# A change to a kernel

A Trainium2 kernel in Tile for eight cores. Each change is traced through the code before it is run; then its result is given, and at the end why.

## The inputs

From the reference program:

~~~python
D_MODEL = 2048
BATCH = 1
SEQ = 256
DEPTH = 2
RMS_EPS = 1e-6
GLA_WIDTH = D_MODEL // 2
GLA_HEADS = 4
GLA_KEY_WIDTH = GLA_WIDTH // 2
GLA_DK = GLA_KEY_WIDTH // GLA_HEADS
GLA_DV = GLA_WIDTH // GLA_HEADS
GLA_GATE_RANK = 16
GLA_GATE_TAU = 16.0
GLA_CHUNK = 64
GLA_SPLITS = (GLA_KEY_WIDTH, GLA_KEY_WIDTH, GLA_WIDTH, GLA_WIDTH, GLA_GATE_RANK)
GLA_COLS = sum(GLA_SPLITS)
RWKV_WIDTH = D_MODEL - GLA_WIDTH
RWKV_HEAD = 64
RWKV_HEADS = RWKV_WIDTH // RWKV_HEAD
RWKV_DECAY_LORA = max(32, int(round(1.8 * RWKV_WIDTH ** 0.5 / 32)) * 32)
RWKV_AAA_LORA = max(32, int(round(1.8 * RWKV_WIDTH ** 0.5 / 32)) * 32)
RWKV_GATE_LORA = max(32, int(round(0.6 * RWKV_WIDTH ** 0.8 / 32)) * 32)
RWKV_SPLITS = (RWKV_WIDTH, RWKV_WIDTH, RWKV_WIDTH, RWKV_DECAY_LORA, RWKV_AAA_LORA, RWKV_GATE_LORA)
RWKV_COLS = sum(RWKV_SPLITS)
RWKV_LN_EPS = RWKV_HEAD * 1e-5
MIX_IN_COLS = GLA_COLS + RWKV_COLS
MOBA_HEADS = 16
MOBA_HD = D_MODEL // MOBA_HEADS
MOBA_BLOCK = 256
~~~

The reference program's inputs, by name, type and shape, before any split over the cores:

~~~text
x: bfloat16 [1, 256, 2048]
norm_mix: bfloat16 [2, 2048]
norm_ffn: bfloat16 [2, 2048]
norm_final: bfloat16 [2048]
mix_in_w: bfloat16 [1, 2048, 6448]
gla_gate_w2: bfloat16 [1, 16, 512]
gla_gate_b: bfloat16 [1, 512]
gla_norm: bfloat16 [1, 256]
rwkv_mu: bfloat16 [1, 3360]
rwkv_w0: bfloat16 [1, 1024]
rwkv_w2: bfloat16 [1, 64, 1024]
rwkv_a0: bfloat16 [1, 1024]
rwkv_a2: bfloat16 [1, 64, 1024]
rwkv_g2: bfloat16 [1, 160, 1024]
rwkv_k_k: bfloat16 [1, 1024]
rwkv_k_a: bfloat16 [1, 1024]
rwkv_r_k: bfloat16 [1, 16, 64]
rwkv_ln_w: bfloat16 [1, 1024]
rwkv_ln_b: bfloat16 [1, 1024]
mix_out_w: bfloat16 [1, 2048, 2048]
attn_qkv_w: bfloat16 [1, 2048, 6144]
attn_out_w: bfloat16 [1, 2048, 2048]
ffn_gate_w: bfloat16 [2, 2048, 5632]
ffn_up_w: bfloat16 [2, 2048, 5632]
ffn_down_w: bfloat16 [2, 5632, 2048]
~~~

## The kernel

This version passes the check below. Parts that the changes do not touch are left out, as marked.

~~~python
import math
import numpy as np
from concourse import mybir
import concourse.bass as bass
AX = ("core_a", "core_b", "hbm")
BF = mybir.dt.bfloat16
F32 = mybir.dt.float32
U16 = mybir.dt.uint16
I32 = mybir.dt.int32
ACT = mybir.ActivationFunctionType
OP = mybir.AluOpType
XY = mybir.AxisListType
PE = mybir.EngineType.PE
ORD = {PE, mybir.EngineType.DVE, mybir.EngineType.Activation}
G8 = [list(range(8))]
KAPPA = -0.6065306597126334
K2 = 0.5 * KAPPA
SYNC = mybir.DependencyInfo(mybir.DependencyClass.Sync, mybir.DependencyReason.DATA)
NOSYNC = mybir.DependencyInfo(mybir.DependencyClass.NoSync, mybir.DependencyReason.DATA)
def input_shard_spec():
    col = (None, None, AX)
    return {
        "mix_in_w": col, "mix_out_w": col, "attn_out_w": col,
        "ffn_gate_w": col, "ffn_up_w": col, "ffn_down_w": (None, AX, None),
        "norm_ffn": (None, AX), "norm_final": (AX,),
        "rwkv_w0": (None, AX), "rwkv_a0": (None, AX), "rwkv_k_k": (None, AX), "rwkv_k_a": (None, AX),
        "rwkv_ln_w": (None, AX), "rwkv_ln_b": (None, AX), "rwkv_r_k": (None, AX, None),
        "rwkv_w2": col, "rwkv_a2": col, "rwkv_g2": col,
        "gla_gate_w2": (None, None, ("core_a", "core_b")), "gla_gate_b": (None, ("core_a", "core_b")),
        "gla_norm": (None, "hbm"),
    }
EARLY = ("dl", "twa", "sqk", "th", "km", "rn", "kn", "am", "E2", "fk", "sg")
MERGE = ("n2", "d20", "d21", "d30", "d31", "dl00", "dl01", "dl10", "dl11", "X00", "X01", "X10", "X11")
def const_tables():
# ... lines 35 to 39 left out
    def blk(b):
        return (i[:, None] // b == i[None, :] // b).astype(np.float32)
# ... lines 42 to 50 left out
    D = (s - (t + 128)).astype(np.float32)
    M = np.where(D <= 0, 0.0, -1e30).astype(np.float32)
# ... lines 53 to 59 left out
def kernel(tc, ins, outs):
# ... lines 61 to 67 left out
    pid = nc.partition_id()
    V, S, T, GP = nc.vector, nc.scalar, nc.tensor, nc.gpsimd
    dma = nc.sync.dma_start
    NCB = cb_np.shape[1]
    with tc.sbuf_pool(name="wp", bufs=1) as wp, tc.sbuf_pool(name="sb", bufs=1) as sb, \
# ... lines 73 to 76 left out
        def ov(h, region, shape, dt, name):
            n = int(np.prod(shape[1:])) * (4 if dt == F32 else 2)
            o = bump.get((h, region), 6688 if region == "m" else 0)
            bump[(h, region)] = o + (n + 31) // 32 * 32
            return (mx0, mx1)[h].tile(shape, dt, name=name, offset=o)
        later_tiles = {}
        def lt(h, shape, dt, name):
            if (h, name) not in later_tiles:
                later_tiles[(h, name)] = ov(h, "l", shape, dt, f"{name}_l{h}")
            return later_tiles[(h, name)]
        def pt(name, bank):
            return psp.tile([128, 512], F32, name=name, tag=f"{bank}_{half[0]}")
        def ptb(name, bank):
            return psp.tile([128, 8, 128], BF, name=name, tag=f"{bank}_{half[0]}")
        def mm(out, lhsT, rhs, start=True, stop=True):
            return T.matmul(out, lhsT, rhs, start=start, stop=stop)
        def rsqrt_mean(y, ss, n, eps, nm):
            t = sb.tile([128, 2], F32, name="nt_" + nm)
            V.tensor_scalar(t[:, 0:1], ss, 0.5 / n, 0.5 * eps, OP.mult, OP.add)
            V.tensor_scalar(y.bitcast(I32), t[:, 0:1].bitcast(I32), -0.5, 1597463007.0 - 2.0 ** 22, OP.mult, OP.add)
            for _ in range(2):
                V.scalar_tensor_tensor(t[:, 1:2], y, t[:, 0:1], y, OP.mult, OP.mult)
                V.scalar_tensor_tensor(y, t[:, 1:2], 1.5, y, OP.subtract, OP.mult)
        g2 = nc.gpsimd.dma_start
        idt = sb.tile([128, 128], BF, name="idt")
        pr0 = sb.tile([16, 128], BF, name="pr0")
        x_sb = [sb.tile([128, 2048], BF, name=f"x_sb{h}", tag=f"t1{h}") for h in range(2)]
        wm = wp.tile([128, 16, 806], BF, name="wm", tag="w_a")
        def ld_wm(a, b):
            dma(out=wm[:, a:b, :], in_=ins["mix_in_w"][0, a * 128:b * 128, :].rearrange("(k p) c -> p k c", p=128))
        q2 = nc.scalar.dma_start
        pr = sb.tile([12, 128], BF, name="pr")
# ... lines 109 to 119 left out
        ident = idt[:]
        lw2 = sb.tile([128, 5, 128], BF, name="lw2")
# ... lines 122 to 128 left out
        cb = sb.tile([128, NCB], BF, name="cb")
# ... lines 130 to 132 left out
        pr2 = sb.tile([6, 128], BF, name="pr2")
        dma(out=pr2[0:2, :], in_=ins["norm_mix"][1, bass.ds(pid * 256, 256)].rearrange("(k p) -> k p", p=128))
        dma(out=pr2[2:6, :], in_=ins["norm_ffn"][:, :].rearrange("l (k p) -> (l k) p", p=128))
        fb = sb.tile([128, 640], BF, name="fb")
# ... lines 137 to 140 left out
        def wdma(out, in_, gate=None):
            i = dma(out=out, in_=in_)
            if gate:
                tc.add_manual_dep(i.ins, pins[gate].ins.name, SYNC, reason="gate")
            n = 3 if len(flight) < 20 else 2
            if len(flight) >= 3:
                tc.add_manual_dep(i.ins, flight[-n].ins.name, SYNC, reason="throttle")
            elif flight_gate:
                tc.add_manual_dep(i.ins, flight_gate[0].ins.name, SYNC, reason="gate")
            flight.append(i)
        flight_gate = []
        wmo = wp.tile([128, 16, 256], BF, name="wmo", tag="w_o")
        wg, wu, wd = [None, None], [None, None], [None, None]
        def load_mo():
            for c in range(4):
                wdma(wmo[:, 4 * c:4 * c + 4, :], ins["mix_out_w"][0, c * 512:(c + 1) * 512, :].rearrange("(k p) c -> p k c", p=128))
        def load_gu(l):
            wg[l] = [wp.tile([128, 2, 704], BF, name=f"wg{l}{c}", tag=f"w_g{c}") for c in range(8)]
            wu[l] = [wp.tile([128, 2, 704], BF, name=f"wu{l}{c}", tag=f"w_u{c}") for c in range(8)]
            for c in range(8):
                wdma(wg[l][c][:], ins["ffn_gate_w"][l, c * 256:(c + 1) * 256, :].rearrange("(k p) c -> p k c", p=128))
                wdma(wu[l][c][:], ins["ffn_up_w"][l, c * 256:(c + 1) * 256, :].rearrange("(k p) c -> p k c", p=128))
        def load_dn(l):
            wd[l] = wp.tile([128, 6, 2048], BF, name=f"wd{l}", tag="w_a")
            for k in range(5):
                wdma(wd[l][:, k, :], ins["ffn_down_w"][l, k * 128:(k + 1) * 128, :], (("qk1", "ff00")[1 - l]) if k == 0 else None)
            wdma(wd[l][0:64, 5, :], ins["ffn_down_w"][l, 640:704, :])
        half[0] = 0
        S.preload_act_table_set("exp_and_others")
        p0 = ptb("p0", "b")
        T.transpose(p0[:, 0, 0:16], pr0[:, :], ident[0:16, 0:16])
        pb0 = sb.tile([128, 16], BF, name="pb0")
        V.tensor_copy(pb0[:], p0[:, 0, 0:16])
        hres = [sb.tile([128, 2, 128], F32, name=f"hres{h}") for h in range(2)]
        Pgb = wp.tile([128, 2, 8, 806], BF, name="Pgb", tag="w_p")
        Pg = [Pgb[:, h, :, :] for h in range(2)]
        xgb = sb.tile([128, 2, 16, 128], BF, name="xgb", tag="t2")
        pps, sss, pk_ = {}, {}, {}
        def x_tr(h, c):
            half[0] = h
            p = ptb(f"xt{h}{c}", f"c{c}")
            for k in range(8):
                T.transpose(p[:, k, :], x_sb[h][:, (8 * c + k) * 128:(8 * c + k + 1) * 128], ident)
            for a in (0, 4):
                k = 8 * c + a
                V.tensor_tensor(xgb[:, h, k:k + 4, :], p[:, a:a + 4, :], pb0[:, k:k + 4].unsqueeze(2).to_broadcast([128, 4, 128]), OP.mult)
        def x_ss(h):
            ss = sss[h] = sb.tile([128, 2], F32, name=f"ssx{h}")
            sq = (mx0, mx1)[h].tile([128, 2048], BF, name=f"sqx{h}", offset=2048)
            S.activation(sq[:], x_sb[h][:], ACT.Square, accum_out=ss[:, 0:1])
            rsqrt_mean(ss[:, 1:2], ss[:, 0:1], 2048, 1e-6, f"x{h}")
            half[0] = h
            pps[h] = [pt(f"pp{h}{j}", "bg"[j]) for j in range(2)]
        def proj_k(h, k):
            for j in range(2):
                i = mm(pps[h][j][:, 0:403], xgb[:, h, k, :], wm[:, k, j * 403:(j + 1) * 403], k == 0, k == 15)
                if j == 0:
                    pk_[h, k] = i
        def proj_send(h):
            ss, pp = sss[h], pps[h]
            po = (mx0, mx1)[h].tile([128, 806], BF, name=f"po{h}", offset=6144)
            S.activation(po[:, 0:403], pp[0][:, 0:403], ACT.Copy, scale=ss[:, 1:2])
            i = V.tensor_scalar(po[:, 403:806], pp[1][:, 0:403], ss[:, 1:2], None, OP.mult)
            if h == 0:
                flight_gate.append(i)
            with tc.collective(replica_groups=G8, shared_outs=[Pg[h]], sems=1, stream=f"s{h}") as cc:
                i = cc.remote_dma_broadcast_einops(Pg[h], po[:], remote_sem=cc.sems[0], repeat="R p f -> S p R f")
                cc.wait_inc(cc.sems[0], i, acquire=[Pg[h]])
        def own_x(h):
            half[0] = h
            p = ptb(f"xr{h}", "g")
            for c in range(2):
                T.transpose(p[:, c, :], x_sb[h][:, bass.ds(pid * 256 + c * 128, 128)], ident)
            S.copy(hres[h][:], p[:, 0:2, :])
            if h == 0:
                T.transpose(p[:, 2, 0:6], pr2[:, :], ident[0:6, 0:6])
                V.tensor_copy(pf[:, 0:5], p[:, 2, 0:5])
                V.tensor_copy(pf[:, 17:18], p[:, 2, 5:6])
        x_ss(0)
        x_ss(1)
        with tc.manual_schedule(engines={PE}):
# ... lines 222 to 232 left out
            for k in range(2):
                proj_k(1, k)
            T.transpose(psw[:, 0, 0:12], pr[:, :], ident[0:12, 0:12])
            for k in range(2, 16):
                proj_k(1, k)
# ... lines 238 to 241 left out
        pf = sb.tile([128, 28], F32, name="pf")
        V.tensor_copy(pf[:, 5:17], psw[:, 0, 0:12])
        V.tensor_scalar(pf[:, 18:20], pf[:, 11:13], 0.5, None, OP.mult)
        V.tensor_scalar(pf[:, 20:21], pf[:, 14:15], 0.5, None, OP.mult)
        V.tensor_scalar(pf[:, 21:22], pf[:, 14:15], -0.5, 1.0, OP.mult, OP.add)
        V.memset(pf[:, 22:23], 10.0 * math.log(2.0))
        V.memset(pf[:, 23:24], -K2)
        V.memset(pf[:, 24:25], K2)
        V.memset(pf[:, 25:26], -0.5)
        V.memset(pf[:, 26:27], 0.5)
        V.memset(pf[:, 27:28], 64e-5)
        gc16 = sb.tile([128, 2], F32, name="gc16")
        V.memset(gc16[:, 0:1], -1.0 / 16)
        V.memset(gc16[:, 1:2], 1.0 / 16)
        rkb = sb.tile([128, 2], BF, name="rkb")
        V.tensor_scalar(rkb[:], cb[:, C_HM:C_HM + 2], pf[:, 15:16], None, OP.mult)
        ones_t = sb.tile([128, 128], F32, name="ones_t")
        V.memset(ones_t[:], 1.0)
        ones_f = ones_t[:]
        m4 = cb[:, C_M4:C_M4 + 512].bitcast(U16)
        m8 = cb[:, C_B8:C_B8 + 128].bitcast(U16)
        minc = cb[:, C_M4 + 128:C_M4 + 256].bitcast(U16)
        one_b = cb[:, C_ONE:C_ONE + 1]
        stA = {}
        trw = [sb.tile([128, 6, 132], BF, name=f"trw{h}") for h in range(2)]
        V.memset(trw[0][:, :, 0:1], 0.0)
        attm_ = [sb.tile([128, 128], BF, name=f"attm{h}") for h in range(2)]
        sc4_ = [[sb.tile([128, 4, 128], BF, name=f"sc4{h}{j}") for j in range(2)] for h in range(2)]
        nd1_ = [sb.tile([128, 2, 128], BF, name=f"nd1{h}") for h in range(2)]
        CS_ = [sb.tile([128, 129], F32, name=f"CS{h}") for h in range(2)]
        for h in range(2):
# ... lines 273 to 276 left out
            V.memset(CS_[h][:, 0:1], 0.0)
        lns, tanhs, pins, later, steps = {}, {}, {}, [], {}
        def mixer(h, oT):
            half[0] = h
            P = Pg[h].rearrange("p r f -> p (r f)")
            merge = {}
            attm, sc4, nd1, CS = attm_[h], sc4_[h], nd1_[h], CS_[h]
            def w(shape, dt, nm):
                reg = "e" if nm in EARLY else "t" if nm in MERGE else "m"
                if reg == "t" and nm in merge:
                    return merge[nm]
                merge[nm] = ov(h, reg, shape, dt, f"{nm}_{h}")
                return merge[nm]
            def after(pin, i):
                if h == 1:
                    tc.add_manual_dep(i.ins, pins[pin].ins.name, NOSYNC, reason="order")
            def before(k, i):
                if h == 0:
                    tc.add_manual_dep(pk_[1, k].ins, i.ins.name, NOSYNC, reason="order")
            def slot(key, i):
                if h == 1:
                    tc.add_manual_dep(steps[key].ins, i.ins.name, NOSYNC, reason="order")
                return i
            def tanh(out, in_, **kw):
                i = S.activation(out, in_, ACT.Tanh, **kw)
                if h == 1:
                    tc.add_manual_dep(pins["lnset"].ins, i.ins.name, NOSYNC, reason="act table")
                tanhs.setdefault(h, []).append(i)
                return i
            def ln(out, in_, **kw):
                i = S.activation(out, in_, ACT.Ln, **kw)
                tc.add_manual_dep(i.ins, pins["lnset"].ins.name, NOSYNC, reason="act table")
                lns.setdefault(h, []).append(i)
            hd = pid // 2
            pr_ = ptb(f"prw{h}", "b")
            i = T.transpose(pr_[:, 3, :], P[:, 6160:6288], ident)
            if h == 1:
                tc.add_manual_dep(i.ins, pins["sc0"].ins.name, NOSYNC, reason="order")
            T.transpose(pr_[:, 4, :], P[:, 6288:6416], ident)
            T.transpose(pr_[:, 5, :], P[:, 6320:6448], ident)
            for j in range(3):
                before(7, T.transpose(pr_[:, j, :], P[:, bass.ds(pid * 128 + 3088 + 1024 * j, 128)], ident))
            tr = trw[h]
            if h == 1:
                V.tensor_copy(tr[:, :, 0:1], trw[0][:, :, 128:129])
            slot(("d3", 1), V.tensor_copy(tr[:, 3:6, 1:129], pr_[:, 3:6, :]))
            slot(("d3", 0), S.copy(tr[:, 0:3, 1:129], pr_[:, 0:3, :]))
            pg = ptb(f"pgla{h}", "g")
            T.transpose(pg[0:16, 2, :], P[:, 3072:3088], ident)
            T.transpose(pg[:, 0, :], P[:, bass.ds(hd * 128, 128)], ident)
            before(8, T.transpose(pg[:, 1, :], P[:, bass.ds(hd * 128 + 512, 128)], ident))
            lr = w([128, 6, 128], BF, "lr")
            dl = w([128, 6, 128], BF, "dl")
            twa = w([128, 128], BF, "twa")
            th = w([128, 2, 128], F32, "th")
            sqk = w([128, 128], BF, "sqk")
            km = w([128, 2], F32, "km")
            rn = w([128, 128], F32, "rn")
            kn = w([128, 128], F32, "kn")
            am = w([128, 128], F32, "am")
            sg = w([128, 2, 128], F32, "sg")
            sgb = w([128, 2, 128], BF, "sgb")
            E1 = w([128, 129], F32, "E1")
            E2 = w([128, 128], F32, "E2")
            fk = w([128, 128], F32, "fk")
            gq = w([128, 128], F32, "gq")
            gl = w([16, 128], BF, "gl")
            qk_ = w([128, 2, 128], BF, "qkT")
            az = w([128, 128], F32, "az")
            la = w([128, 128], F32, "la")
            rk = w([128, 2, 128], BF, "rk")
            bt = w([128, 128], BF, "bt")
            kt = w([128, 128], BF, "kt")
            pwa = pt(f"pwa{h}", "c0")
            pk = pt(f"pk{h}", "c1")
            pz = pt(f"pz{h}", "g")
            og = P[:, bass.ds(pid * 128 + 2048, 128)]
            def shift(j):
                return V.scalar_tensor_tensor(lr[:, j, :], dl[:, j, :], pf[:, 5 + j:6 + j], tr[:, j, 1:129], OP.mult, OP.add)
            with tc.manual_schedule(engines={mybir.EngineType.DVE, mybir.EngineType.Activation} if h == 0 else {mybir.EngineType.SP}):
                V.tensor_tensor(dl[:, 3:6, :], tr[:, 3:6, 0:128], tr[:, 3:6, 1:129], OP.subtract)
                slot(("X", 0, 1), shift(3))
                slot(("D", 0, 0), tanh(twa[:], lr[:, 3, :]))
                before(9, mm(pwa[:, 128:256], lw2[:, 1, :], lr[:, 3, :]))
                i = mm(pwa[:, 0:128], lw2[:, 0, :], twa[:])
                before(10, i)
                slot(("px", 1, 0), i)
                V.tensor_tensor(dl[:, 0:3, :], tr[:, 0:3, 0:128], tr[:, 0:3, 1:129], OP.subtract)
                slot(("D", 0, 1), shift(1))
                GP.tensor_scalar(lr[:, 0, :], dl[:, 0, :], pf[:, 5:6], None, OP.mult)
                GP.tensor_tensor(lr[:, 0, :], lr[:, 0, :], tr[:, 0, 1:129], OP.add)
                slot(("X", 1, 0), tanh(th[:, 0, :], pwa[:, 0:128], scale=0.5, bias=pf[:, 18:19]))
                S.activation(sqk[:], lr[:, 1, :], ACT.Square, scale=pf[:, 13:14])
                i = mm(pk[:, 0:128], cb[:, C_B64:C_B64 + 128], sqk[:])
                before(12, i)
                slot(("px", 2, 0), i)
                slot(("D", 1, 0), tanh(th[:, 1, :], pwa[:, 128:256], scale=0.5, bias=pf[:, 19:20]))
                V.tensor_copy(gl[:], pg[0:16, 2, :])
                mm(pz[:, 0:128], lw2[0:16, 4, :], gl[:])
                V.tensor_tensor_scan(CS[:, 1:129], ones_f, th[:, 0, :], 0.0, OP.add, OP.add)
                slot(("X", 1, 1), V.tensor_scalar(km[:], pf[:, 23:25], CS[:, 64:65], None, OP.mult))
                V.tensor_scalar(kn[:], pk[:, 0:128], 1e-24, 0.5, OP.max, OP.mult)
                V.tensor_scalar(rn[:].bitcast(I32), kn[:].bitcast(I32), -0.5, 1597463007.0 - 2.0 ** 22, OP.mult, OP.add)
                S.activation(E1[:], CS[:], ACT.Exp, scale=K2, bias=km[:, 0:1])
                S.activation(fk[:], th[:, 1, :], ACT.Identity, scale=pf[:, 20:21], bias=pf[:, 21:22])
                S.activation(E2[:], CS[:, 1:129], ACT.Exp, scale=-K2, bias=km[:, 1:2])
                fill = [lambda: shift(4), lambda: shift(5),
                        lambda: V.tensor_tensor(rk[:, 1, :], lr[:, 0, :], E1[:, 1:129], OP.mult),
                        lambda: V.tensor_tensor(fk[:], fk[:], lr[:, 1, :], OP.mult),
                        lambda: V.tensor_tensor(kt[:], fk[:], E2[:], OP.mult)]
                for n_ in range(2):
                    V.tensor_tensor(am[:], rn[:], rn[:], OP.mult)
                    fill.pop(0)()
                    V.tensor_tensor(am[:], am[:], kn[:], OP.mult)
                    fill.pop(0)()
                    V.scalar_tensor_tensor(rn[:], am[:], 1.5, rn[:], OP.subtract, OP.mult)
                    if n_ == 0:
                        fill.pop(0)()
                        slot(("X", 2, 0), tanh(sg[:], lr[:, 4:6, :], scale=0.5))
                        tanh(gq[:], og, scale=0.5)
                S.activation(am[:], th[:, 1, :], ACT.Identity, scale=-0.5, bias=pf[:, 25:26])
                V.scalar_tensor_tensor(kn[:], lr[:, 1, :], pf[:, 13:14], rn[:], OP.mult, OP.mult)
                V.tensor_tensor(rk[:, 0, :], kn[:], E1[:, 0:128], OP.mult)
                V.tensor_tensor(am[:], am[:], kn[:], OP.mult)
                V.tensor_tensor(bt[:], am[:], E2[:], OP.mult)
                S.copy(qk_[:], pg[:, 0:2, :])
            S.activation(az[:], pz[:, 0:128], ACT.Abs, bias=pf[:, 16:17])
            S.activation(az[:], az[:], ACT.Exp, scale=-1.0)
            V.tensor_scalar(la[:], pz[:, 0:128], pf[:, 16:17], 0.0, OP.add, OP.min)
            if h == 0:
                pins["lnset"] = S.preload_act_table_set("natural_log_exp_and_others")
                for t_ in tanhs[h]:
                    tc.add_manual_dep(pins["lnset"].ins, t_.ins.name, NOSYNC, reason="act table")
            ln(az[:], az[:], bias=1.0)
            rkk = w([128, 128], BF, "rkk")
            psc = [pt(f"psc{h}{j}", f"c{j}") for j in range(2)]
            for j in range(2):
                q = slice(64 * j, 64 * j + 64)
                mm(psc[j][:, 256:512], bt[q, :], rk[q, :, :])
            for j in range(2):
                V.copy_predicated(nd1[:, j, :], m8, psc[j][:, 256:384])
            for j in range(2):
                q = slice(64 * j, 64 * j + 64)
                pins[f"sc{h}"] = mm(psc[j][:, 0:256], kt[q, :], rk[q, :, :])
            m_ = pf[:, 7:8]
            i = GP.tensor_scalar(lr[:, 2, :], dl[:, 2, :], m_, None, OP.mult)
            if h == 0:
                tc.add_manual_dep(i.ins, pins["sc0"].ins.name, NOSYNC, reason="order")
            GP.tensor_tensor(lr[:, 2, :], lr[:, 2, :], tr[:, 2, 1:129], OP.add)
            i = GP.tensor_tensor(rkk[:], lr[:, 0, :], fk[:], OP.mult)
            if h == 0:
                tc.add_manual_dep(i.ins, pins["sc0"].ins.name, NOSYNC, reason="order")
            pn = ptb(f"pn{h}", "b")
            for j in range(2):
                T.transpose(pn[:, j, :], nd1[:, j, :], ident)
            nd0 = w([128, 2, 128], BF, "nd0")
            S.copy(nd0[:], pn[:, 0:2, :])
            p1 = w([128, 2, 2, 128], BF, "p1")
            V.tensor_tensor(p1[:, :, 1, :], nd1[:], ident.unsqueeze(1).to_broadcast([128, 2, 128]), OP.add)
            V.tensor_tensor(p1[:, :, 0, :], nd0[:], ident.unsqueeze(1).to_broadcast([128, 2, 128]), OP.add)
            S.activation(sgb[:], sg[:], ACT.Identity, scale=0.5, bias=pf[:, 26:27])
            for j in range(2):
                V.copy_predicated(sc4[j][:].rearrange("p a t -> p (a t)"), m4, psc[j][:])
            lv = w([128, 2, 4, 128], BF, "lv")
            for j in range(2):
                i = GP.tensor_tensor(lv[:, j, :, :], sc4[j][:, 2, :].unsqueeze(1).to_broadcast([128, 4, 128]),
                                 cb[:, C_LEV:C_LEV + 512].rearrange("p (l t) -> p l t", l=4), OP.mult)
                after("op0", i)
            def evac(j, dst, src, key=None):
                if h == 0 and j == 1:
                    i = V.tensor_copy(dst, src)
                else:
                    i = S.copy(dst, src)
                if h == 0 and key:
                    steps[key] = i
            pa = pt(f"pa{h}", "b")
            pav = pa[:].rearrange("p (j a t) -> p j a t", j=2, a=2)
            for j in range(2):
                mm(pav[:, j, 0, :], nd1[:, j, :], nd0[:, j, :])
                mm(pav[:, j, 1, :], nd0[:, j, :], nd1[:, j, :])
            n2 = w([128, 2, 2, 128], BF, "n2")
            S.copy(n2[:], pav[:])
            def grow(name, j, d, parts, extra=None):
                p = pt(name, f"c{j}")
                v = p[:, 0:384].rearrange("p (a t) -> p a t", a=3)
                with tc.manual_schedule(engines={PE}):
                    mm(v[:, 0:2, :], ident, d, True, False)
                    for a_ in range(2):
                        mm(v[:, a_, :], parts[a_][0], parts[a_][1], False, a_ == 1)
                    if extra:
                        mm(v[:, 2, :], extra[0], extra[1])
                return v
            ds = []
            for j in range(2):
                v = grow(f"pb{h}{j}", j, p1[:, j], ((n2[:, j, 1, :], p1[:, j, 0, :]), (p1[:, j, 0, :], n2[:, j, 1, :])),
                         (n2[:, j, 0, :], n2[:, j, 1, :]))
                d = w([128, 3, 128], BF, f"d2{j}")
                evac(j, d[:], v)
                ds.append(d)
            for j in range(2):
                d = ds[j]
                v = grow(f"pd{h}{j}", j, d[:, 0:2, :], ((d[:, 2, :], d[:, 0, :]), (d[:, 0, :], d[:, 2, :])))
                dn = w([128, 2, 128], BF, f"d3{j}")
                evac(j, dn[:], v[:, 0:2, :], ("d3", j))
                ds[j] = dn
            own_x(h)
            pv = ptb(f"pv{h}", "g")
            T.transpose(pv[:, 0, :], lr[:, 2, :], ident)
            if h == 0:
                T.transpose(pv[:, 1, :], kt[:], ident)
                T.transpose(pv[:, 2, :], bt[:], ident)
            nv = 3 if h == 0 else 1
            vt = w([128, 3, 128], BF, f"vt{h}")
            S.copy(vt[:, 0:nv, :], pv[:, 0:nv, :])
            def solve_rhs():
                s0 = None
                if h == 1:
                    s0 = w([128, 128], BF, "s0")
                    em = w([128, 1], F32, "em")
                    S.activation(em[:], CS[:, 64:65], ACT.Exp, scale=K2)
                    V.tensor_scalar(s0[:], stA["rw"][:], em[:], None, OP.mult)
                prh = pt(f"prh{h}", "g")
                with tc.manual_schedule(engines={PE}):
                    if h == 1:
                        mm(prh[:, 0:128], rk[:, 0, :], s0[:], True, False)
                    for j in range(2):
                        v_ = slice(64 * j, 64 * j + 64)
                        mm(prh[:, v_], sc4[j][:, 0, :], vt[:, 0, v_], h == 0, h == 0 or j == 1)
                rhs = w([128, 128], BF, "rhs")
                S.copy(rhs[:], prh[:, 0:128])
                return s0, rhs
            if h == 0:
# ... lines 509 to 513 left out
            bon = w([128, 130], F32, "bon")
            S.copy(bon[:], pG[:, 0:130])
            BB = w([128, 128], F32, "BB")
            LG = w([128, 128], F32, "LG")
            for j in range(2):
                v_ = slice(64 * j, 64 * j + 64)
                V.scalar_tensor_tensor(BB[:, v_], vt[:, 0, v_], bon[:, 128 + j:129 + j], fb[:, 128 + 64 * j:192 + 64 * j], OP.mult, OP.add)
            after("op0", GP.tensor_tensor(BB[:], BB[:], bon[:, 0:128], OP.mult))
            after("op0", GP.tensor_tensor(LG[:], fb[:, 0:128], bon[:, 0:128], OP.mult))
            for l in range(4):
                for j in range(2):
                    d = ds[j]
                    px = pt(f"px{h}{l}{j}", f"c{j}")
                    i = mm(px[:, 0:128], lv[:, j, l, :], d[:, 0, :])
                    if h == 0:
                        steps["px", l, j] = i
                    if h == 1 and l == 0:
                        tc.add_manual_dep(i.ins, pins["op0"].ins.name, NOSYNC, reason="order")
                    if h == 1 and l == 1:
                        later.append(i)
                    X = w([128, 128], BF, f"X{l % 2}{j}")
                    evac(j, X[:], px[:, 0:128], ("X", l, j))
                    dn = w([128, 2, 128], BF, f"dl{l % 2}{j}")
                    if l < 3:
                        v = grow(f"py{h}{l}{j}", j, d[:, 0:2, :], ((d[:, 1, :], X[:]), (X[:], d[:, 1, :])))
                        evac(j, dn[:], v[:, 0:2, :], ("D", l, j))
                    else:
                        py = pt(f"py{h}{l}{j}", f"c{j}")
                        with tc.manual_schedule(engines={PE}):
                            mm(py[:, 0:128], ident, d[:, 1, :], True, False)
                            mm(py[:, 0:128], X[:], d[:, 1, :], False, True)
                        evac(j, dn[:, 1, :], py[:, 0:128])
                    ds[j] = dn
            if h == 1:
                s0, rhs = solve_rhs()
            pu = pt(f"pu{h}", "b")
            for j in range(2):
                v_ = slice(64 * j, 64 * j + 64)
                mm(pu[:, v_], ds[j][:, 1, :], rhs[:, v_])
            U = w([128, 128], BF, "U")
            S.copy(U[:], pu[:, 0:128])
            pY = pt(f"pY{h}", "c0")
            with tc.manual_schedule(engines={PE}):
                if h == 1:
                    mm(pY[:, 0:128], rk[:, 1, :], s0[:], True, False)
                    for j in range(2):
                        v_ = slice(64 * j, 64 * j + 64)
                        mm(pY[:, v_], sc4[j][:, 1, :], vt[:, 0, v_], False, False)
                    for j in range(2):
                        v_ = slice(64 * j, 64 * j + 64)
                        mm(pY[:, v_], sc4[j][:, 3, :], U[:, v_], False, j == 1)
                else:
                    for j in range(2):
                        v_ = slice(64 * j, 64 * j + 64)
                        mm(pY[:, v_], sc4[j][:, 1, :], vt[:, 0, v_], True, False)
                        mm(pY[:, v_], sc4[j][:, 3, :], U[:, v_], False, True)
            st = w([128, 2, 6], F32, "st")
            mv = w([128, 2, 2], F32, "mv")
# ... lines 572 to 577 left out
            for j in range(2):
                V.bn_aggr(mv[:, j, :], st[:, j, :])
            for j in range(2):
                v_ = slice(64 * j, 64 * j + 64)
                V.scalar_tensor_tensor(yn[:, v_], pY[:, v_], mv[:, j, 0:1], LG[:, v_], OP.subtract, OP.mult)
            rv = w([128, 2, 2], F32, "rv")
            V.tensor_scalar(rv[:, 0, :], mv[:, :, 1], 0.5, 32e-5, OP.mult, OP.add)
            V.tensor_scalar(rs[:].bitcast(I32), rv[:, 0, :].bitcast(I32), -0.5, 1597463007.0 - 2.0 ** 22, OP.mult, OP.add)
            for n_ in range(2):
                V.tensor_tensor(rv[:, 1, :], rs[:], rs[:], OP.mult)
                V.tensor_tensor(rv[:, 1, :], rv[:, 1, :], rv[:, 0, :], OP.mult)
                V.scalar_tensor_tensor(rs[:], rv[:, 1, :], 1.5, rs[:], OP.subtract, OP.mult)
            for j in range(2):
                v_ = slice(64 * j, 64 * j + 64)
                lasty = V.scalar_tensor_tensor(oc[:, 1, v_], yn[:, v_], rs[:, j:j + 1], BB[:, v_], OP.mult, OP.add)
            if h == 0:
                pS = pt("pS", "c1")
                with tc.manual_schedule(engines={PE}):
                    mm(pS[:, 0:128], vt[:, 1, :], vt[:, 0, :], True, False)
                    mm(pS[:, 0:128], vt[:, 2, :], U[:], False, True)
                srw = sb.tile([128, 128], F32, name="srw")
                V.scalar_tensor_tensor(srw[:], pS[:, 0:128], E1[:, 128:129], cb[:, C_B64:C_B64 + 128], OP.mult, OP.mult)
                stA["rw"] = srw
            GP.tensor_scalar(gq[:], gq[:], 0.5, 0.5, OP.mult, OP.add)
            GP.tensor_tensor(gq[:], gq[:], og, OP.mult)
            GP.tensor_tensor(gq[:], gq[:], fb[:, 256:384], OP.mult)
            V.tensor_tensor(la[:], la[:], az[:], OP.subtract)
            gc = w([128, 128], F32, "gc")
            V.tensor_tensor_scan(gc[:], ones_f, la[:], 0.0, OP.mult, OP.add)
            gm = w([128, 2], F32, "gm")
            V.tensor_scalar(gm[:], gc16[:], gc[:, 63:64], None, OP.mult)
            gE = w([128, 2, 128], F32, "gE")
            S.activation(gE[:, 0, :], gc[:], ACT.Exp, scale=1.0 / 16, bias=gm[:, 0:1])
            S.activation(gE[:, 1, :], gc[:], ACT.Exp, scale=-1.0 / 16, bias=gm[:, 1:2])
            qt = w([128, 128], BF, "qt")
            ktl = w([128, 128], BF, "ktl")
            V.scalar_tensor_tensor(qt[:], qk_[:, 0, :], 128 ** -0.5, gE[:, 0, :], OP.mult, OP.mult)
            V.tensor_tensor(ktl[:], qk_[:, 1, :], gE[:, 1, :], OP.mult)
            pat = pt(f"pat{h}", "g")
            after("op0", mm(pat[:, 0:128], ktl[:], qt[:]))
            V.copy_predicated(attm[:], minc, pat[:, 0:128])
            Vo = P[:, bass.ds(pid * 128 + 1024, 128)]
            Vx = P[:, bass.ds(hd * 512 - pid * 128 + 1152, 128)]
            if h == 1:
                gs0 = w([128, 256], BF, "gs0")
                gem = w([128, 1], F32, "gem")
                S.activation(gem[:], gc[:, 63:64], ACT.Exp, scale=1.0 / 16)
                V.tensor_scalar(gs0[:], stA["gl"][:], gem[:], None, OP.mult)
            po_ = pt(f"pog{h}", "g")
# ... lines 627 to 634 left out
            S.activation(osq[:], po_[:, 0:256], ACT.Square, accum_out=sso[:, 0:1])
            V.tensor_tensor(osb[:], po_[:, 0:128], gq[:], OP.mult)
            rsqrt_mean(sso[:, 1:2], sso[:, 0:1], 256, 1e-6, f"g{h}")
            V.tensor_scalar(oc[:, 0, :], osb[:], sso[:, 1:2], None, OP.mult)
            if h == 0:
                pkt = ptb("pkt", "g")
                T.transpose(pkt[:, 0, :], ktl[:], ident)
                ktm = w([128, 128], BF, "ktm")
                S.copy(ktm[:], pkt[:, 0, :])
                pSg = pt("pSg", "g")
                with tc.manual_schedule(engines={PE}):
                    mm(pSg[:, 128:256], ktm[:], Vx)
                    mm(pSg[:, 0:128], ktm[:], Vo)
                sgl = sb.tile([128, 256], F32, name="sgl")
# ... lines 649 to 651 left out
            for c in range(2):
                i = T.transpose(pot[:, c, :], oc[:, c, :], ident)
                tc.add_manual_dep(i.ins, lasty.ins.name, NOSYNC, reason="order")
            pins[f"oT{h}"] = S.copy(oT[:], pot[:, 0:2, :])
        bias = sb.tile([128, 2, 256], F32, name="bias")
        def make_bias():
            cf = lt(0, [128, 512], F32, "cf")
            slo = sb.tile([128, 2], F32, name="slo")
            g2(out=cf[:], in_=cf_d[:, 0:512])
            g2(out=slo[:], in_=sl_d[bass.ds(pid, 1), :].to_broadcast([128, 2]))
            g2(out=fb[:, 384:640], in_=ins["norm_final"][:].unsqueeze(0).to_broadcast([128, 256]))
            for j in range(2):
                i = V.scalar_tensor_tensor(bias[:, j, :], cf[:, 0:256], slo[:, j:j + 1], cf[:, 256:512], OP.mult, OP.add)
                tc.add_manual_dep(i.ins, pins["ff00"].ins.name, NOSYNC, reason="order")
        def gather(h, dst, src):
            with tc.collective(replica_groups=G8, shared_outs=[dst], sems=1, stream=f"s{h}") as cc:
                i = cc.remote_dma_broadcast_einops(dst, src, remote_sem=cc.sems[0], repeat="R p f -> S p R f")
                cc.wait_inc(cc.sems[0], i, acquire=[dst])
        def a2a(h, dst, src):
            with tc.collective(replica_groups=G8, shared_outs=[dst], sems=1, stream=f"s{h}") as cc:
                i = cc.remote_dma_broadcast_einops(dst, src, remote_sem=cc.sems[0], rearrange="R p S f -> S p R f")
                cc.wait_inc(cc.sems[0], i, acquire=[dst])
        oTt = [sb.tile([128, 2, 128], BF, name=f"oT{h}") for h in range(2)]
        oAllb = sb.tile([128, 2, 8, 256], BF, name="oAllb", tag="t2")
        oAll = [oAllb[:, h, :, :] for h in range(2)]
        pay = [sb.tile([128, 258], BF, name=f"pay{h}") for h in range(2)]
        hAll = [lt(h, [128, 8, 258], BF, "hAll") for h in range(2)]
        zrt = [sb.tile([128, 8, 256], BF, name=f"zr{h}", tag=f"t1{h}") for h in range(2)]
# ... lines 680 to 682 left out
        def hi_lo(h, ss):
            V.tensor_copy(pay[h][:, 256:257], ss)
            V.tensor_tensor(pay[h][:, 257:258], ss, pay[h][:, 256:257], OP.subtract)
        def gcols(stage):
            return ((2, 3), (0, 1), (4, 17))[stage]
        phs = {}
        def sqs(h, stage):
            half[0] = h
            sqh = lt(h, [128, 256], BF, "sqh")
            g = gcols(stage)
            S.activation(sqh[:].rearrange("p (c t) -> p c t", c=2), hres[h][:], ACT.Square)
            for c in range(2):
                V.tensor_scalar(pay[h][:, c * 128:(c + 1) * 128], hres[h][:, c, :], pf[:, g[c]:g[c] + 1], None, OP.mult)
        def pss(h):
            half[0] = h
            sqh = lt(h, [128, 256], BF, "sqh")
            p = pt(f"pss{h}", "b")
            for c in range(2):
                mm(p[:, 0:1], sqh[:, c * 128:(c + 1) * 128], one_b, c == 0, c == 1)
            hi_lo(h, p[:, 0:1])
            gather(h, hAll[h][:], pay[h][:])
        def og(h):
            gather(h, oAll[h], oTt[h][:].rearrange("p c t -> p (c t)"))
        def op(h, wo, mixer_order):
            half[0] = h
            ps_ = [pt(f"pop{h}{c}", f"c{c}") for c in range(2)]
            with tc.manual_schedule(engines={PE}):
                for c in range(2):
                    for n in range(16):
                        R, cc_ = n // 2, n % 2
                        kt_ = cc_ * 8 + R if mixer_order else 2 * R + cc_
                        pins[f"op{h}"] = mm(ps_[c][:, 0:128], wo[:, kt_, c * 128:(c + 1) * 128], oAll[h][:, R, cc_ * 128:(cc_ + 1) * 128], n == 0, n == 15)
            for c in range(2):
                V.tensor_tensor(hres[h][:, c, :], ps_[c][:, 0:128], hres[h][:, c, :], OP.add)
        def rstd(h):
            half[0] = h
            r = sb.tile([128, 4], F32, name=f"r{h}")
            V.reduce_sum(r[:, 0:1], hAll[h][:, :, 256:258], axis=XY.XY)
            rsqrt_mean(r[:, 1:2], r[:, 0:1], 2048, 1e-6, f"r{h}")
            return r
        fst, rs_ = {}, {}
        def rst(h, f):
            r = rs_[h] = rstd(h)
            if f:
                V.tensor_scalar(r[:, 2:3], r[:, 1:2], 0.5, None, OP.mult)
                V.tensor_tensor(r[:, 3:4], r[:, 2:3], r[:, 1:2], OP.mult)
        def gu(h, l, j, k0, k1):
# ... lines 730 to 735 left out
            with tc.manual_schedule(engines={PE}):
                for k in range(k0, k1):
                    xT = hAll[h][:, k // 2, (k % 2) * 128:(k % 2) * 128 + 128]
                    i = mm(pgt[:, 0:nj], xT, wg[l][k // 2][:, k % 2, js], k == 0, k == 15)
                    pins.setdefault(f"ff{h}{l}", i)
                    mm(pup[:, 0:nj], xT, wu[l][k // 2][:, k % 2, js], k == 0, k == 15)
        def silu(h, j):
            act = lt(h, [128, 704], BF, "act")
            sgt = lt(h, [128, 704], F32, "sgt")
            r = rs_[h]
            pgt, pup = fst[h]
            js = slice(j * 384, 384 + j * 320)
            nj = 384 - 64 * j
            S.activation(sgt[:, js], pgt[:, 0:nj], ACT.Tanh, scale=r[:, 2:3])
            V.scalar_tensor_tensor(sgt[:, js], sgt[:, js], 1.0, pgt[:, 0:nj], OP.add, OP.mult)
            V.scalar_tensor_tensor(act[:, js], pup[:, 0:nj], r[:, 3:4], sgt[:, js], OP.mult, OP.mult)
        def atr(h, j):
            half[0] = h
            act = lt(h, [128, 704], BF, "act")
            if j == 0:
                fst[h, "at"] = ptb(f"pact{h}", "c0")
            pat_ = fst[h, "at"]
            aT = lt(h, [128, 6, 128], BF, "aT")
            for k in range(3 * j, 3 * j + 3):
                n = 128 if k < 5 else 64
                T.transpose(pat_[0:n, k, :], act[:, k * 128:k * 128 + n], ident)
            if j == 0:
                S.copy(aT[:, 0:3, :], pat_[:, 0:3, :])
            else:
                S.copy(aT[:, 3:5, :], pat_[:, 3:5, :])
                V.tensor_copy(aT[0:64, 5, :], pat_[0:64, 5, :])
# ... lines 767 to 798 left out
        kT = sb.tile([128, 2, 256], BF, name="kT")
        vT = [sb.tile([128, 256], BF, name=f"vT{h}") for h in range(2)]
# ... lines 801 to 818 left out
        def pqt(h):
            half[0] = h
            qk = lt(h, [128, 512], BF, "qk")
            pq = ptb(f"pqT{h}", "b")
            for j in range(4):
                T.transpose(pq[:, j, :], qk[:, j * 128:(j + 1) * 128], ident)
            qT = lt(h, [128, 2, 128], BF, "qT")
            S.copy(qT[:], pq[:, 0:2, :])
            V.tensor_copy(kT[:, :, h * 128:(h + 1) * 128], pq[:, 2:4, :])
# ... lines 828 to 840 left out
        def soft(h):
            nk = 128 * (h + 1)
            lg, mx = lt(h, [128, 2, 256], F32, "lg"), lt(h, [128, 2], F32, "mx")
            pe_ = lt(h, [128, 2, 256], BF, "pe_")
            sm = lt(h, [128, 2], F32, "sm")
            for j in range(2):
                S.activation(pe_[:, j, 0:nk], lg[:, j, 0:nk], ACT.Exp, bias=mx[:, j:j + 1], accum_out=sm[:, j:j + 1])
            V.reciprocal(sm[:], sm[:])
            dg = lt(h, [128, 2, 128], BF, "dg")
            for j in range(2):
                V.tensor_scalar(dg[:, j, :], ident, sm[:, j:j + 1], None, OP.mult)
        def ppt(h):
            half[0] = h
            pe_ = lt(h, [128, 2, 256], BF, "pe_")
            dg = lt(h, [128, 2, 128], BF, "dg")
            pp_ = pt(f"ppt{h}", "b")[:].rearrange("p (a t) -> p a t", a=4)
            n = 0
            for j in range(2):
                for b in range(h + 1):
                    mm(pp_[:, n, :], pe_[:, j, b * 128:(b + 1) * 128], dg[:, j, :])
                    n += 1
            pT = lt(h, [128, 4, 128], BF, "pT")
            V.tensor_copy(pT[:, 0:n, :], pp_[:, 0:n, :])
        def poa(h):
            half[0] = h
            pT = lt(h, [128, 4, 128], BF, "pT")
            po = pt(f"poa{h}", "c0")
            n = 0
            with tc.manual_schedule(engines={PE}):
                for j in range(2):
                    for b in range(h + 1):
                        mm(po[:, j * 128:(j + 1) * 128], vT[b][:, j * 128:(j + 1) * 128], pT[:, n, :], b == 0, b == h)
                        n += 1
            S.copy(oTt[h][:], po[:, 0:256].rearrange("p (c t) -> p c t", c=2))
            og(h)
        hts = {}
        def fin1(h):
            half[0] = h
            hf = lt(h, [128, 256], F32, "hf")
            V.tensor_tensor(hf[:], phs[h][:, 0:256], hts[h][:].rearrange("p c t -> p (c t)"), OP.add)
            sqf = lt(h, [128, 256], BF, "sqh")
            ssf = sb.tile([128, 1], F32, name=f"ssf{h}")
            S.activation(sqf[:], hf[:], ACT.Square, accum_out=ssf[:])
            V.tensor_tensor(pay[h][:, 0:256], hf[:], fb[:, 384:640], OP.mult)
            hi_lo(h, ssf[:])
            gather(h, hAll[h][:], pay[h][:])
        def fin2(h):
            r = rstd(h)
            o = osb_
            def v(a, b):
                return o[:, h, a * 256:b * 256].rearrange("p (r f) -> p r f", r=b - a)
            S.activation(v(0, 3), hAll[h][:, 0:3, 0:256], ACT.Copy, scale=r[:, 1:2])
            V.tensor_scalar(v(3, 8), hAll[h][:, 3:8, 0:256], r[:, 1:2], None, OP.mult)
            nc.scalar.dma_start(out=outs[0][0, h * 128:(h + 1) * 128, 0:768], in_=o[:, h, 0:768])
            dma(out=outs[0][0, h * 128:(h + 1) * 128, 768:2048], in_=o[:, h, 768:2048])
        def res_tok(h):
            half[0] = h
            idf_t = lt(h, [128, 128], F32, "idf")
            V.tensor_copy(idf_t[:], ident)
            idf = idf_t[:]
            p = pt(f"prt{h}", "g")
            hb = lt(h, [128, 2, 128], F32, "htok")
            for c in range(2):
                T.transpose(p[:, c * 128:(c + 1) * 128], hres[h][:, c, :], idf)
            V.tensor_copy(hb[:], p[:, 0:256].rearrange("p (c t) -> p c t", c=2))
            hts[h] = hb
# ... lines 907 to 916 left out
        wqkv = wp.tile([128, 16, 3, 256], BF, name="wqkv", tag="w_p")
# ... lines 918 to 922 left out
        for i in later:
            tc.add_manual_dep(i.ins, pins["ff00"].ins.name, NOSYNC, reason="order")
# ... lines 925 to 927 left out
        with tc.manual_schedule(engines=ORD):
            silu(0, 1)
            op(1, wmo, True)
            wao = wp.tile([128, 16, 256], BF, name="wao", tag="w_o")
# ... lines 932 to 996 left out
            osb_ = sb.tile([128, 2, 2048], BF, name="o_sb", tag="t2")
# ... lines 998 to 1026 left out
~~~

## The check

Each version is built for the chip and then run in the instruction-level simulator with its race detector on. The run must end, and the outputs must be finite and agree with the reference within bounds. A version can fail by a data race, a semaphore race, a deadlock, NaN or inf, wrong values, a read of memory that it has not written, or a refusal by the build. The simulator fills memory that was never written with NaN and refuses most reads of bytes that still belong to an earlier tile. Tile gives a tile its slot at its first write; tiles of one tag take their slots in the order in which the code first writes them, while other ready work may be reordered; a deadlock over slots is found when the kernel is built.

## Change 1, to the kernel above

~~~diff
--- before.py
+++ after.py
@@ -299,14 +299,8 @@
                 return i
             def tanh(out, in_, **kw):
                 i = S.activation(out, in_, ACT.Tanh, **kw)
-                if h == 1:
-                    tc.add_manual_dep(pins["lnset"].ins, i.ins.name, NOSYNC, reason="act table")
                 tanhs.setdefault(h, []).append(i)
                 return i
-            def ln(out, in_, **kw):
-                i = S.activation(out, in_, ACT.Ln, **kw)
-                tc.add_manual_dep(i.ins, pins["lnset"].ins.name, NOSYNC, reason="act table")
-                lns.setdefault(h, []).append(i)
             hd = pid // 2
             pr_ = ptb(f"prw{h}", "b")
             i = T.transpose(pr_[:, 3, :], P[:, 6160:6288], ident)
@@ -315,6 +309,9 @@
             T.transpose(pr_[:, 4, :], P[:, 6288:6416], ident)
             T.transpose(pr_[:, 5, :], P[:, 6320:6448], ident)
             for j in range(3):
+                if h == 1 and j == 2:
+                    slot(("px", 0, 0), T.transpose(pr_[:, j, :], P[:, bass.ds(pid * 128 + 3088 + 1024 * j, 128)], ident))
+                    continue
                 before(7, T.transpose(pr_[:, j, :], P[:, bass.ds(pid * 128 + 3088 + 1024 * j, 128)], ident))
             tr = trw[h]
             if h == 1:
@@ -354,33 +351,50 @@
             def shift(j):
                 return V.scalar_tensor_tensor(lr[:, j, :], dl[:, j, :], pf[:, 5 + j:6 + j], tr[:, j, 1:129], OP.mult, OP.add)
             with tc.manual_schedule(engines={mybir.EngineType.DVE, mybir.EngineType.Activation} if h == 0 else {mybir.EngineType.SP}):
-                V.tensor_tensor(dl[:, 3:6, :], tr[:, 3:6, 0:128], tr[:, 3:6, 1:129], OP.subtract)
-                slot(("X", 0, 1), shift(3))
-                slot(("D", 0, 0), tanh(twa[:], lr[:, 3, :]))
+                slot(("X", 0, 1), V.tensor_tensor(dl[:, 3:6, :], tr[:, 3:6, 0:128], tr[:, 3:6, 1:129], OP.subtract))
+                slot(("D", 0, 1), shift(3))
+                slot(("X", 1, 0), tanh(twa[:], lr[:, 3, :]))
                 before(9, mm(pwa[:, 128:256], lw2[:, 1, :], lr[:, 3, :]))
                 i = mm(pwa[:, 0:128], lw2[:, 0, :], twa[:])
                 before(10, i)
-                slot(("px", 1, 0), i)
-                V.tensor_tensor(dl[:, 0:3, :], tr[:, 0:3, 0:128], tr[:, 0:3, 1:129], OP.subtract)
-                slot(("D", 0, 1), shift(1))
+                slot(("px", 2, 0), i)
+                slot(("X", 1, 1), V.tensor_tensor(dl[:, 0:3, :], tr[:, 0:3, 0:128], tr[:, 0:3, 1:129], OP.subtract))
+                if h == 1:
+                    for j in (4, 5):
+                        GP.tensor_scalar(lr[:, j, :], dl[:, j, :], pf[:, 5 + j:6 + j], None, OP.mult)
+                        GP.tensor_tensor(lr[:, j, :], lr[:, j, :], tr[:, j, 1:129], OP.add)
+                slot(("D", 1, 1), shift(1))
                 GP.tensor_scalar(lr[:, 0, :], dl[:, 0, :], pf[:, 5:6], None, OP.mult)
                 GP.tensor_tensor(lr[:, 0, :], lr[:, 0, :], tr[:, 0, 1:129], OP.add)
-                slot(("X", 1, 0), tanh(th[:, 0, :], pwa[:, 0:128], scale=0.5, bias=pf[:, 18:19]))
+                slot(("X", 2, 0), tanh(th[:, 0, :], pwa[:, 0:128], scale=0.5, bias=pf[:, 18:19]))
                 S.activation(sqk[:], lr[:, 1, :], ACT.Square, scale=pf[:, 13:14])
                 i = mm(pk[:, 0:128], cb[:, C_B64:C_B64 + 128], sqk[:])
                 before(12, i)
-                slot(("px", 2, 0), i)
-                slot(("D", 1, 0), tanh(th[:, 1, :], pwa[:, 128:256], scale=0.5, bias=pf[:, 19:20]))
+                slot(("px", 3, 0), i)
+                slot(("D", 2, 0), tanh(th[:, 1, :], pwa[:, 128:256], scale=0.5, bias=pf[:, 19:20]))
                 V.tensor_copy(gl[:], pg[0:16, 2, :])
                 mm(pz[:, 0:128], lw2[0:16, 4, :], gl[:])
                 V.tensor_tensor_scan(CS[:, 1:129], ones_f, th[:, 0, :], 0.0, OP.add, OP.add)
-                slot(("X", 1, 1), V.tensor_scalar(km[:], pf[:, 23:25], CS[:, 64:65], None, OP.mult))
+                slot(("X", 3, 1), V.tensor_scalar(km[:], pf[:, 23:25], CS[:, 64:65], None, OP.mult))
                 V.tensor_scalar(kn[:], pk[:, 0:128], 1e-24, 0.5, OP.max, OP.mult)
                 V.tensor_scalar(rn[:].bitcast(I32), kn[:].bitcast(I32), -0.5, 1597463007.0 - 2.0 ** 22, OP.mult, OP.add)
                 S.activation(E1[:], CS[:], ACT.Exp, scale=K2, bias=km[:, 0:1])
                 S.activation(fk[:], th[:, 1, :], ACT.Identity, scale=pf[:, 20:21], bias=pf[:, 21:22])
                 S.activation(E2[:], CS[:, 1:129], ACT.Exp, scale=-K2, bias=km[:, 1:2])
-                fill = [lambda: shift(4), lambda: shift(5),
+                S.activation(th[:, 1, :], th[:, 1, :], ACT.Identity, scale=-0.5, bias=pf[:, 25:26])
+                def gate():
+                    tanh(gq[:], og, scale=0.5)
+                    i = S.activation(az[:], pz[:, 0:128], ACT.Abs, bias=pf[:, 16:17])
+                    if h == 1:
+                        tc.add_manual_dep(i.ins, pins["oT0"].ins.name, NOSYNC, reason="order")
+                    S.activation(az[:], az[:], ACT.Exp, scale=-1.0)
+                    if h == 0:
+                        S.preload_act_table_set("natural_log_exp_and_others")
+                        S.activation(az[:], az[:], ACT.Ln, bias=1.0)
+                        S.preload_act_table_set("exp_and_others")
+                def nop():
+                    pass
+                fill = [lambda: shift(4) if h == 0 else nop(), lambda: shift(5) if h == 0 else nop(),
                         lambda: V.tensor_tensor(rk[:, 1, :], lr[:, 0, :], E1[:, 1:129], OP.mult),
                         lambda: V.tensor_tensor(fk[:], fk[:], lr[:, 1, :], OP.mult),
                         lambda: V.tensor_tensor(kt[:], fk[:], E2[:], OP.mult)]
@@ -392,22 +406,23 @@
                     V.scalar_tensor_tensor(rn[:], am[:], 1.5, rn[:], OP.subtract, OP.mult)
                     if n_ == 0:
                         fill.pop(0)()
-                        slot(("X", 2, 0), tanh(sg[:], lr[:, 4:6, :], scale=0.5))
-                        tanh(gq[:], og, scale=0.5)
-                S.activation(am[:], th[:, 1, :], ACT.Identity, scale=-0.5, bias=pf[:, 25:26])
+                        tanh(sg[:], lr[:, 4:6, :], scale=0.5)
+                        if h == 0:
+                            gate()
                 V.scalar_tensor_tensor(kn[:], lr[:, 1, :], pf[:, 13:14], rn[:], OP.mult, OP.mult)
                 V.tensor_tensor(rk[:, 0, :], kn[:], E1[:, 0:128], OP.mult)
-                V.tensor_tensor(am[:], am[:], kn[:], OP.mult)
+                V.tensor_tensor(am[:], th[:, 1, :], kn[:], OP.mult)
                 V.tensor_tensor(bt[:], am[:], E2[:], OP.mult)
                 S.copy(qk_[:], pg[:, 0:2, :])
-            S.activation(az[:], pz[:, 0:128], ACT.Abs, bias=pf[:, 16:17])
-            S.activation(az[:], az[:], ACT.Exp, scale=-1.0)
             V.tensor_scalar(la[:], pz[:, 0:128], pf[:, 16:17], 0.0, OP.add, OP.min)
-            if h == 0:
-                pins["lnset"] = S.preload_act_table_set("natural_log_exp_and_others")
+            if h == 1:
+                gate()
+                lnset = S.preload_act_table_set("natural_log_exp_and_others")
                 for t_ in tanhs[h]:
-                    tc.add_manual_dep(pins["lnset"].ins, t_.ins.name, NOSYNC, reason="act table")
-            ln(az[:], az[:], bias=1.0)
+                    tc.add_manual_dep(lnset.ins, t_.ins.name, NOSYNC, reason="act table")
+                i = S.activation(az[:], az[:], ACT.Ln, bias=1.0)
+                tc.add_manual_dep(i.ins, lnset.ins.name, NOSYNC, reason="act table")
+                tc.add_manual_dep(lnset.ins, pins["oT0"].ins.name, NOSYNC, reason="order")
             rkk = w([128, 128], BF, "rkk")
             psc = [pt(f"psc{h}{j}", f"c{j}") for j in range(2)]
             for j in range(2):
@@ -436,7 +451,7 @@
             V.tensor_tensor(p1[:, :, 0, :], nd0[:], ident.unsqueeze(1).to_broadcast([128, 2, 128]), OP.add)
             S.activation(sgb[:], sg[:], ACT.Identity, scale=0.5, bias=pf[:, 26:27])
             for j in range(2):
-                V.copy_predicated(sc4[j][:].rearrange("p a t -> p (a t)"), m4, psc[j][:])
+                after("gn0", V.copy_predicated(sc4[j][:].rearrange("p a t -> p (a t)"), m4, psc[j][:]))
             lv = w([128, 2, 4, 128], BF, "lv")
             for j in range(2):
                 i = GP.tensor_tensor(lv[:, j, :, :], sc4[j][:, 2, :].unsqueeze(1).to_broadcast([128, 4, 128]),
@@ -590,6 +605,7 @@
             for j in range(2):
                 v_ = slice(64 * j, 64 * j + 64)
                 lasty = V.scalar_tensor_tensor(oc[:, 1, v_], yn[:, v_], rs[:, j:j + 1], BB[:, v_], OP.mult, OP.add)
+            pins[f"gn{h}"] = lasty
             if h == 0:
                 pS = pt("pS", "c1")
                 with tc.manual_schedule(engines={PE}):
~~~

### Trace

1. The hunks in order.
 (a) `tanh` loses its `lnset` edge, and `ln` is removed; together with (f), `pins["lnset"]` and `lns` lose their printed writers.
 (b) For h=1 the transpose of j=2 into `pr_` (tag `b_1`) gets a `slot(("px", 0, 0), ...)` edge.
 (c) Slot keys move later: `X 0 1`, `D 0 1`, `X 1 0`, `px 2 0`, `X 1 1`, `D 1 1`, `X 2 0`, `px 3 0`, `D 2 0`, `X 3 1`. For h=1, `lr[:, 4]` and `lr[:, 5]` move to GpSimd.
 (d) `th[:, 1, :]` is rewritten in place. `gate()` holds the tanh of `og`, Abs of `pz`, Exp, and for h=0 two table preloads around Ln.
 (e) For h=0, `gate()` is called inside the manual block after the first Newton round. `am` is now formed from `th`.
 (f) For h=1, `gate()`, a local `lnset` and Ln come after the block, with edges from `oT0`.
 (g) The `sc4` copies get `after("gn0", ...)`, and `pins["gn{h}"] = lasty` is added.

2. Are all the slot keys recorded before they are used? With h=0, `steps["px", l, j]` is set for l = 0..3. `evac(..., ("X", l, j))` also runs for l = 0..3, and `("D", l, j)` for l < 3. A key is stored through `if h == 0 and key`. The highest keys used are `("px",3,0)`, `("X",3,1)` and `("D",2,0)`, and all three exist. `pins["gn0"]` and `pins["oT0"]` are set in the h=0 body, before h=1 reads them. No lookup fails among the printed lines. Whether a left-out line still reads `pins["lnset"]` or `lns` cannot be seen.

3. Do the slot edges form a cycle? `slot` makes an h=0 step wait for an h=1 instruction. The h=1 chain is `pr_` transposes, `tr`, `dl`, `lr[3]`, `twa`, `pwa`, `th[0]`, then `CS` and `km`. It lives in tags `b_1`, `c0_1` and `c1_1`, and draws on h=0 through `trw[0]` column 128 and the `sc0` order. Both precede h=0's d3 steps. First key: `("px",0,0)` waits for a transpose that needs `P` and `b_1`. Middle: `("px",2,0)` waits for the `pwa` matmul, after `twa`, which is itself placed before `("X",1,0)`. Last: `("X",3,1)` waits for `km`, which needs `th[0]`, already placed before `("X",2,0)`. The chain runs one way only.

4. Can the reverse edges close a loop? `gn0` is h=0's `lasty` and needs h=0's Y. Holding h=1's `sc4` until then holds `psc1*` in `c0_1` and `c1_1`, while h=0 uses the `_0` tags. None of the h=1 instructions that h=0 awaits depends on `sc4`. The same holds for Abs and `lnset` of h=1 behind `oT0`: `oT0` needs only h=0 work and the slotted h=1 instructions, none of which reads h=1's `az`. These edges point forward.

5. Is the in-place `th[:, 1, :]` safe? `fk` reads it first, as `S.activation(fk[:], th[:, 1, :], ...)`. The new Identity then overwrites it on the same engine, with the same address per element. The last reader is `V.tensor_tensor(am[:], th[:, 1, :], kn[:], OP.mult)`, a tracked read after write. The value, -0.5·th - 0.5, is what `am` used to hold. The Newton loop still uses `am` as scratch and finishes before that multiply. The numbers are unchanged.

6. The GpSimd operands for h=1: `lr`, `dl`, `tr` and `pf` are all SBUF tiles, so the Trainium skill's rule that GpSimd has no access to PSUM is kept. `sg` reads `lr[:, 4:6, :]` afterwards, and `dl[:, 3:6]` is written before. The h=1 fill list calls `nop()` twice and still pops in the right order.

7. `gate()` for h=0 needs `pz` to be written. What must happen before `mm(pz[:, 0:128], lw2[0:16, 4, :], gl[:])` can run? `pg = ptb(f"pgla{h}", "g")` and `pz = pt(f"pz{h}", "g")` both have tag `g_0` for h=0, since the tag is `f"{bank}_{half[0]}"`. How many slots has that tag? The names are b, g, c0 and c1 for two halves, eight tags. Each tile is 512·4 = 2048 bytes, or 8·128·2 = 2048, which is one bank. The Trainium skill's PSUM page gives 8 banks per partition, so each of the eight tags has exactly one slot. The pool line is left out, but no larger count would fit.

8. So `pz` gets its slot, at its first write, only when `pg` is released, which is after all accessors of `pg`. Those are the three transposes, `V.tensor_copy(gl[:], pg[0:16, 2, :])`, and `S.copy(qk_[:], pg[:, 0:2, :])`. The last is on ScalarE and stands at the end of the manual block, after the loop.

9. Where does ScalarE first read `pz`? Before the change, Abs stood after the block, so behind `S.copy(qk_...)`: `qk_` copy, `pg` freed, `pz` matmul, Abs. Inside the block no ScalarE or VectorE instruction touched `pz`, and `la` stands outside. Now the h=0 order on ScalarE is: `twa`, `th[0]`, `sqk`, `th[1]`, `E1`, `fk`, `E2`, Identity on `th`, tanh `sg`, tanh `gq`, **Abs of `pz`**, Exp, preload, Ln, preload, then `S.copy(qk_[:], pg[:, 0:2, :])`.

10. May the scheduler lift the copy above Abs? For h=0 the block is opened with `engines={DVE, Activation}`, so both engines keep the written order there; only PE is free. The copy stays behind Abs. Abs needs the `pz` matmul, the matmul needs slot `g_0`, the slot needs the release of `pg`, and the release needs the copy. That is a closed ring of four. Reordering PE does not help, because the matmul itself lacks a slot.

11. Does h=1 share this? Its block is opened with `{SP}`, so ScalarE is not held there, and its `gate()` follows the copy in the text anyway. `g_1` is freed normally.

12. The table loads for h=0: Ln sits between the preload of `natural_log_exp_and_others` and that of `exp_and_others`, in manual order, so neighbouring Exp and Tanh would find a set that holds them. For h=1, `lnset` follows all `tanhs[1]`, and Ln follows `lnset`. For h=1, the order of tanh `gq` against Ln is settled by those edges. Nothing here outranks step 10.

13. Weighing: the ring over `g_0` is independent of timing and is met on every schedule, while slots are assigned at build time. The other places close, apart from the unseen users of `lnset`. The forecast is a deadlock over slots found by the build: `pz0` waits for `pgla0`, whose last reader is queued behind the reader of `pz0`.

Verdict before the run: it deadlocks (chance of passing: 5 in 100).

### Result

The version deadlocked.

~~~text
concourse.bass_interp.DeadlockException: Deadlock detected!
Tile pz0_451 (needed by I-468, InstMatmult from kernel.py::92) is waiting for a slot of tag 'g_0' of pool 'ps' (bufs=1); all of that tag's slots are held by pgla0_423.
Tile xr1_1013 (needed by I-1014, InstMatmult from kernel.py::213) is waiting for a slot of tag 'g_1' of pool 'ps' (bufs=1); all of that tag's slots are held by pz1_890.
Tile pb10_975 (needed by I-978, InstMatmult from kernel.py::92) is waiting for a slot of tag 'c0_1' of pool 'ps' (bufs=1); all of that tag's slots are held by psc10_943.
Tile pb11_985 (needed by I-988, InstMatmult from kernel.py::92) is waiting for a slot of tag 'c1_1' of pool 'ps' (bufs=1); all of that tag's slots are held by psc11_944.
If the tiles on a line above must be live at the same time, raise bufs= for their tag or give some of them another tag.
Core 0, ins I-485, InstActivation from kernel.py::387 deadlocked waiting for instruction I-468, InstMatmult from kernel.py::92 to complete in instruction I-485
Core 0, ins I-486, InstActivation from kernel.py::390 deadlocked waiting for instruction I-485, InstActivation from kernel.py::387 to complete in instruction I-486
Core 0, ins I-487, InstLoadActFuncSet from kernel.py::392 deadlocked waiting for instruction I-486, InstActivation from kernel.py::390 to start in instruction I-487
Core 0, ins I-488, InstActivation from kernel.py::393 deadlocked waiting for instruction I-486, InstActivation from kernel.py::390 to complete in instruction I-488
Core 0, ins I-488, InstActivation from kernel.py::393 deadlocked waiting for instruction I-487, InstLoadActFuncSet from kernel.py::392 to start in instruction I-488
Core 0, ins I-489, InstLoadActFuncSet from kernel.py::394 deadlocked waiting for instruction I-488, InstActivation from kernel.py::393 to start in instruction I-489
[cut]
~~~

## Trying a fix

Steps 7 to 10 found this ring: `pz0_451` (I-468) lacks slot `g_0`, held by `pgla0_423`; I-485, the Abs at line 387, waits for I-468 ahead of the `qk_` copy. That copy must precede `gate()` in the held ScalarE order. The `_1` lines follow through `oT0` and `gn0`.

~~~diff
--- before.py
+++ after.py
@@ -383,4 +383,5 @@
                 S.activation(E2[:], CS[:, 1:129], ACT.Exp, scale=-K2, bias=km[:, 1:2])
                 S.activation(th[:, 1, :], th[:, 1, :], ACT.Identity, scale=-0.5, bias=pf[:, 25:26])
+                S.copy(qk_[:], pg[:, 0:2, :])
                 def gate():
                     tanh(gq[:], og, scale=0.5)
@@ -414,5 +415,4 @@
                 V.tensor_tensor(am[:], th[:, 1, :], kn[:], OP.mult)
                 V.tensor_tensor(bt[:], am[:], E2[:], OP.mult)
-                S.copy(qk_[:], pg[:, 0:2, :])
             V.tensor_scalar(la[:], pz[:, 0:128], pf[:, 16:17], 0.0, OP.add, OP.min)
             if h == 1:
~~~

The copy needs only the `pg` transposes. With the earlier `gl` copy it releases `pgla0`, so the `pz` matmul and then Abs can proceed; no tile or byte is added. The waiting `_1` tiles should clear once `oT0` and `gn0` run. Remaining risks are a hidden ring through the moved slot keys, a half 1 tanh placed between the two table loads of half 0, and a left-out reader of `lns`. These weigh less than the closed ring did. Chance of passing: 82 in 100.

The patched version passed the check.

The run confirms that the earlier copy clears the ring and that no second fault follows; the patched version was not run on a chip. It cures the fault for the check and keeps all of the change, but the copy now stands ahead of `tanh(sg[:], ...)`. "The copy needs only the `pg` transposes" is false for half 0: held order also puts it behind ScalarE's earlier work. `lns` readers were a guess.

## Why change 1 failed

The rule that decides the case comes from Tile: a slot is freed only after all accessors of its tile. With one slot for two tiles, no reader of the second may stand, in a held engine order, before a reader of the first. Before the change Abs stood after the block, behind `S.copy(qk_[:], pg[:, 0:2, :])`; that position protected both lines.

On a chip. The build stops while the instructions are being ordered, so no program exists and nothing reaches a chip.

The trace in hindsight. Steps 7 to 10 decided it and hold: one slot for the tag, the copy as a reader of `pg` that had to finish, and Abs placed ahead of it in fixed ScalarE order. Step 7 derived the single slot with the pool line left out, and the message confirms it.

One false remark, without effect: step 10 says "only PE is free", but the block names just DVE and Activation, so GpSimd is free as well.

Step 2 left open whether unseen lines still read `pins["lnset"]` or `lns`. The patched version restores neither and passed, so no such reader makes the check fail. The `gn0` and `oT0` edges and the moved slot keys of steps 3 and 4 also stand in it.

To carry over. When a read of a tile is moved earlier in a fixed engine order, check whether the tile shares a one-slot tag with an earlier tile, and whether an access of that earlier tile now stands behind the moved read on the same engine.
